# A change to a kernel

A Trainium2 kernel in Tile. Each change is traced through the code before it is run; then its result is given, and at the end why.

## The inputs

From the reference program:

~~~python
D_MODEL = 1024
BATCH = 1
SEQ = 512
DEPTH = 2
HEAD_DIM = 64
A_HEADS = 8
A_KV_HEADS = 2
B_GROUPS = ((128, 1), (512, 4), (2048, 16))
B_HEADS_PER_GROUP = 4
B_HEADS = len(B_GROUPS) * B_HEADS_PER_GROUP
GRID_W = 64
ROPE_THETA = 10000.0
Q_BLOCK = 128
N_EXPERTS = 16
N_GROUPS = 4
EXPERTS_PER_GROUP = N_EXPERTS // N_GROUPS
TOP_K = 2
D_EXPERT = 256
LN_EPS = 1e-5
RMS_EPS = 1e-6
DN_ALPHA = (2.0 * DEPTH) ** 0.25
DN_BETA = (8.0 * DEPTH) ** -0.25
A_Q = A_HEADS * HEAD_DIM
A_KV = A_KV_HEADS * HEAD_DIM
B_W = B_HEADS * HEAD_DIM
B_OUT = B_HEADS_PER_GROUP * HEAD_DIM
N_IN = A_Q + 2 * A_KV + 3 * B_W + 2 * D_MODEL
IN_SPLITS = (A_Q, A_Q + A_KV, A_Q + 2 * A_KV, A_Q + 2 * A_KV + B_W,
             A_Q + 2 * A_KV + 2 * B_W, A_Q + 2 * A_KV + 3 * B_W)
kernel_name = "hybrid_gqa_dilated_moe_encoder"
_drawn_inputs = setup_inputs
def setup_inputs(seed: int = 0) -> dict:
    key = jax.random.key(seed)
    ks = jax.random.split(key, 24)
    f32 = jnp.float32
    n = lambda k, shape, sc: jax.random.normal(k, shape, f32) * sc
    d = D_MODEL
    return {
        "x": n(ks[0], (BATCH, SEQ, d), 1.0),
        "c": n(ks[1], (BATCH, d), 1.0),
        "w_ada": n(ks[2], (DEPTH, d, 6 * d), 0.5 * d ** -0.5),
        "b_ada": n(ks[3], (DEPTH, 6 * d), 0.02),
        "w_in": n(ks[4], (DEPTH, d, N_IN), d ** -0.5),
        "q_norm_g": 1.0 + n(ks[5], (DEPTH, HEAD_DIM), 0.02),
        "k_norm_g": 1.0 + n(ks[6], (DEPTH, HEAD_DIM), 0.02),
        "w_branch_a": n(ks[7], (DEPTH, A_Q, d), A_Q ** -0.5),
        "w_branch_b": n(ks[8], (DEPTH, B_OUT, d), B_OUT ** -0.5),
        "w_out": n(ks[9], (DEPTH, d, d), DN_BETA * d ** -0.5),
        "ln1_g": 1.0 + n(ks[10], (DEPTH, d), 0.02),
        "ln1_b": n(ks[11], (DEPTH, d), 0.02),
        "w_router": n(ks[12], (d, N_EXPERTS), d ** -0.5),
        "router_bias": n(ks[13], (N_EXPERTS,), 0.01),
        "w_exp_gate": n(ks[14], (DEPTH, N_EXPERTS, d, D_EXPERT), d ** -0.5),
        "w_exp_up": n(ks[15], (DEPTH, N_EXPERTS, d, D_EXPERT), d ** -0.5),
        "w_exp_down": n(ks[16], (DEPTH, N_EXPERTS, D_EXPERT, d), DN_BETA * D_EXPERT ** -0.5),
        "ln2_g": 1.0 + n(ks[17], (DEPTH, d), 0.02),
        "ln2_b": n(ks[18], (DEPTH, d), 0.02),
    }
def setup_inputs(seed=0):
    import zlib
    import numpy as np
    out = dict(_drawn_inputs(seed))
    spreads = {}
    factors = {'b_ada': 4.042, 'q_norm_g': 25.739, 'k_norm_g': 25.245, 'router_bias': 3.338}
    for name, (base, spread) in spreads.items():
        noise = np.random.default_rng([zlib.crc32(name.encode()), seed]).standard_normal(out[name].shape)
        drawn = base * np.exp(spread * noise) if base else spread * noise
        out[name] = __import__('jax').numpy.asarray(drawn.astype(out[name].dtype))
    for name, factor in factors.items():
        out[name] = (out[name] * factor).astype(out[name].dtype)
    return out
~~~

## The kernel

This version passes the check below. Parts that the changes do not touch are left out, as marked.

~~~python
from contextlib import ExitStack
import numpy as np
import concourse.bass as bass
import concourse.tile as tile
from concourse import mybir
F32 = mybir.dt.float32
F32R = mybir.dt.float32r
BF16 = mybir.dt.bfloat16
I32 = mybir.dt.int32
AF = mybir.ActivationFunctionType
OP = mybir.AluOpType
X = mybir.AxisListType.X
PSUM = bass.MemoryType.PSUM
DRAM = bass.MemoryType.DRAM
P = 128
S = 512
D = 1024
NT = S // P
DEPTH = 2
HD = 64
NE = 16
NG = 4
CAP = 128
LIM = CAP
ALPHA = float((2.0 * DEPTH) ** 0.25)
LN_EPS = 1e-5
RMS_EPS = 1e-6
FAR = 1.0e6
NEG = -1.0e30
_COLS = {}
def constants():
    parts = []
    off = [0]
    def add(name, a):
        a = np.asarray(a, np.float32).reshape(P, -1)
        _COLS[name] = (off[0], a.shape[1])
        off[0] += a.shape[1]
        parts.append(a)
# ... lines 39 to 42 left out
    row = np.repeat(np.arange(S // 64), 64).astype(np.float32)
    col = np.tile(np.arange(64), S // 64).astype(np.float32)
# ... lines 45 to 51 left out
    slope = np.exp2(-8.0 * np.arange(1, 13) / 12).astype(np.float32)
    def bias(g, dist, valid):
        b = -slope[4 * g:4 * g + 4, None, None] * dist[None].astype(np.float32)
        b = np.where(valid[None], b, np.float32(NEG))
        return b[[0, 2, 1, 3]].transpose(1, 0, 2)
# ... lines 57 to 61 left out
    add("eid", np.tile(np.arange(NE), (P, 1)))
    add("tokv", np.stack([2 * (np.arange(NT)[None, :] * P + p[:, None]) + k for k in range(2)], 1))
    add("enc4", np.tile(4 - np.arange(16) % 4, (P, 1)))
# ... lines 65 to 70 left out
def build(tc, A, out, dbg=None):
    nc = tc.nc
    dbg = dbg or {}
    with ExitStack() as es:
        pool = lambda **k: es.enter_context(tc.tile_pool(**k))
        cst = pool(name="cst", bufs=1)
        wp = pool(name="wp", bufs=2)
        fp = pool(name="fp", bufs=NF4)
        rp = pool(name="rp", bufs=NROW)
        ep = pool(name="ep", bufs=NE8)
        sp = pool(name="sp", bufs=5)
        sm = pool(name="sm", bufs=4)
        ps = pool(name="ps", bufs=1, space=PSUM)
        dr = pool(name="dr", bufs=1, space=DRAM)
        V, ACT, PE, PO, SY = nc.vector, nc.scalar, nc.tensor, nc.gpsimd, nc.sync
        def f4(name, shape, dt=F32):
            return fp.tile([P] + list(shape), dt, tag="f4", name=name)
        def e8(name, shape, dt=F32):
            return ep.tile([P] + list(shape), dt, tag="e8", name=name)
        def sc(name, shape, dt=F32, p=P):
            return sp.tile([p] + list(shape), dt, tag="sc", name=name)
        def small(name, shape, dt=F32, bufs=4, p=P):
            return sm.tile([p] + list(shape), dt, tag=name, name=name, bufs=bufs)
        def pmm(shape, name="mm"):
            return ps.tile(shape, F32, tag="mm", name=name, bufs=2)
        def ptp(shape, name="tp", dt=F32):
            return ps.tile(shape, dt, tag="tp", name=name, bufs=2)
        def pat(shape, name="at"):
            return ps.tile(shape, F32, tag="at", name=name, bufs=4)
        def dump(name, ap, view):
            if name in dbg:
                SY.dma_start(view(dbg[name]), ap)
        csrc = A["consts"]
        ct = {}
        for n in ("ident", "ones", "eid", "tokv", "enc4", "sel", "mhalf"):
            o, w = _COLS[n]
            t = cst.tile([P, w], F32, name="c_" + n)
            ACT.dma_start(t, csrc[:, o:o + w])
            ct[n] = t
        ident, ones = ct["ident"], ct["ones"]
        identr = cst.tile([P, P], F32R, name="identr")
        V.tensor_copy(identr, ident)
        trib = cst.tile([P, P], BF16, name="trib")
        PO.dma_start(trib, csrc[:, _COLS["tri"][0]:_COLS["tri"][0] + P])
        oneb = cst.tile([P, P], BF16, name="oneb")
# ... lines 116 to 119 left out
        tokv = cst.tile([P, 2, NT], I32, name="tokv")
        V.tensor_copy(tokv, ct["tokv"].rearrange("p (k t) -> p k t", k=2))
        farv = cst.tile([P, NE], I32, name="farv")
        V.memset(farv, 1 << 20)
        cond = cst.tile([P, 8], F32, name="cond")
        craw = cst.tile([P, 8], F32, name="craw")
# ... lines 126 to 128 left out
        brows = cst.tile([P, P], F32, name="brows")
        ACT.dma_start(brows[0:96, :], A["b_ada"].rearrange("l (c n) -> (l c) n", n=P))
        wrt = cst.tile([P, 8, NE], F32, name="wrt")
        ACT.dma_start(wrt, A["w_router"].rearrange("(k p) e -> p k e", p=P))
        rbias = cst.tile([P, NE], F32, name="rbias")
        ACT.dma_start(rbias, A["router_bias"][None, :].to_broadcast([P, NE]))
        y2 = dr.tile([2 * S, D], F32, name="y2")
        moddr = {(l, k): dr.tile([1, D], F32, name=f"mod{l}_{k}") for l in range(DEPTH) for k in range(6)}
        xdr = dr.tile([S, D], F32, name="xdr")
        def wraw(src, shape, name="raw"):
            raw = wp.tile([P] + shape, F32, tag="raw", name=name, bufs=NRAW)
            SY.dma_start(raw, src)
            return raw
        def wsplit(src, shape, big=False):
            raw = wraw(src, shape)
            a = shape[0]
            h = a // 2
            hs = []
            if big:
                Hb = e8("wHb", shape, F32R)
                Lb = e8("wLb", shape, F32R)
            for i in range(2):
                s = slice(i * h, (i + 1) * h)
                if big:
                    H, L = Hb[:, s], Lb[:, s]
                else:
                    H = wp.tile([P, h] + shape[1:], F32R, tag="wH", name="wH", bufs=NWH)
                    L = wp.tile([P, h] + shape[1:], F32R, tag="wL", name="wL", bufs=NWH)
                ACT.copy(H, raw[:, s])
                V.tensor_sub(L, raw[:, s], H.bitcast(F32))
                hs.append((H, L))
            return lambda k, c: tuple(z[:, k % h, c] for z in hs[k // h])
        def gemm3(o, ks, lf, rf):
            n = len(ks)
            for i, k in enumerate(ks):
                lH, lL = lf(k)
                rH, rL = rf(k)
                PE.matmul(o, lhsT=lH, rhs=rH, start=(i == 0), stop=False)
                PE.matmul(o, lhsT=lH, rhs=rL, start=False, stop=False)
                PE.matmul(o, lhsT=lL, rhs=rH, start=False, stop=(i == n - 1))
        def row_load(src):
            r = rp.tile([P, D], F32, tag="row", name="row")
            ACT.dma_start(r, src.to_broadcast([P, D]))
            return r
        def ada_acc(l, c):
            acc = sc("acc", [512])
            for h in range(2):
                raw = wraw(A["w_ada"][l, h * 512:(h + 1) * 512, c * 512:(c + 1) * 512]
                           .rearrange("(k p) n -> p k n", p=P), [4, 512], name="araw")
                for k in range(4):
                    ck = cond[:, 4 * h + k:4 * h + k + 1]
                    if h == 0 and k == 0:
                        V.tensor_scalar(acc, raw[:, k, :], ck, None, op0=OP.mult)
                    else:
                        V.scalar_tensor_tensor(acc, raw[:, k, :], ck, acc, op0=OP.mult, op1=OP.add)
            return acc
        def ada_sum(l, c, m):
            acc = ada_acc(l, c)
            p = pmm([P, 512], "adap")
            PE.matmul(p[0:m, :], lhsT=ones[:, 0:m], rhs=acc, start=True, stop=False)
            for i in range(4):
                j = 48 * l + 4 * c + i
                PE.matmul(p[0:m, i * P:(i + 1) * P], lhsT=ident[0:96, j:j + 1].to_broadcast([96, m]), rhs=brows[0:96, :],
                          start=False, stop=(i == 3))
            return p
        def ada_now(l, kind):
            r = rp.tile([P, D], F32, tag="row", name="row")
            for i in range(2):
                p = ada_sum(l, 2 * kind + i, P)
                if kind in (1, 4):
                    V.tensor_scalar(r[:, i * 512:(i + 1) * 512], p, 1.0, None, op0=OP.add)
                else:
                    V.tensor_copy(r[:, i * 512:(i + 1) * 512], p)
            return r
        def ada_later(l, kind, i):
            p = ada_sum(l, 2 * kind + i, 1)
            r = sc("adar", [512])
            if kind in (1, 4):
                V.tensor_scalar(r[0:1, :], p[0:1, :], 1.0, None, op0=OP.add)
            else:
                V.tensor_copy(r[0:1, :], p[0:1, :])
            PO.dma_start(moddr[l, kind][:, i * 512:(i + 1) * 512], r[0:1, :])
        def pool_rsqrt(name, src, eps, mult, n):
            r = small(name, [n])
            PO.tensor_scalar(r, src, mult, eps, op0=OP.mult, op1=OP.add)
            PO.tensor_tensor(r, r, mhalf[:, :n], op=OP.pow)
            return r
        def norm(src, name, g, b):
            st = small("st", [2, 6])
            for i in range(2):
                V.bn_stats(st[:, i, :], src[:, i * 512:(i + 1) * 512])
            mv = small("mv", [2])
            V.bn_aggr(mv, st.rearrange("p a b -> p (a b)"))
            r = pool_rsqrt("rstd", mv[:, 1:2], LN_EPS, 1.0, 1)
            n = f4(name, [D])
            V.scalar_tensor_tensor(n, src, mv[:, 0:1], g, op0=OP.subtract, op1=OP.mult)
            V.scalar_tensor_tensor(n, n, r, b, op0=OP.mult, op1=OP.add)
            return n
        def transposes(src, dst, n, w=P):
            for i in range(n):
                PE.transpose(dst[:, i, :], src(i), ident)
        def split_ps(p, H, L):
            ACT.copy(H, p)
            V.tensor_sub(L, p, H.bitcast(F32))
        def tcols(t):
            return slice(t * P, (t + 1) * P)
        def layer(l, xt):
# ... lines 236 to 252 left out
            def hcol(k, s):
                return hH[k // 2][:, k % 2, s], hL[k // 2][:, k % 2, s]
            def wblk(c):
                return wsplit(w_in[:, c:c + 256].rearrange("(k p) n -> p k n", p=P), [8, 256])
# ... lines 257 to 276 left out
            for b in range(3):
                W = wblk(256 * b)
                for t in range(NT):
                    p = pmm([P, 256])
                    gemm3(p, range(8), lambda k: hcol(k, tcols(t)), lambda k: W(k, slice(0, 256)))
                    if b < 2:
                        ACT.copy(qk[t][:, 256 * b:256 * b + 256], p)
                    else:
                        ACT.copy(qk[t][:, 512:640], p[:, 0:128])
                        ACT.copy(vA[:, t, :], p[:, 128:256])
            todo = [(l, k, i) for k in (2, 3, 4, 5) for i in range(2)]
            if l + 1 < DEPTH:
                todo += [(l + 1, k, i) for k in (1, 0) for i in range(2)]
            def ada_step():
                if todo:
                    ada_later(*todo.pop(0))
            qB, kB, vB = [], [], []
            def perm(ap, g, b):
                if g == 0:
                    return ap[..., tcols(b)]
                return ap.rearrange("p (t c) -> p c t", c=4)[:, b, :]
            def fill_b():
                for g in range(3):
                    qkb = e8("qkB", [4, S])
                    for which, lst in ((0, qB), (1, kB)):
                        W = wblk(768 + 768 * which + 256 * g)
                        dst = qkb[:, 2 * which:2 * which + 2, :]
                        for c in range(2):
                            p = pmm([P, S])
                            gemm3(p, range(8), lambda k: W(k, slice(c * P, (c + 1) * P)),
                                  lambda k: hcol(k, slice(0, S)))
# ... lines 308 to 311 left out
                    W = wblk(2304 + 256 * g)
# ... lines 313 to 330 left out
            def fill_g():
                for j in range(4):
                    dst = e8("gate", [4, S])
                    for b in range(2):
                        W = wblk(3072 + 512 * j + 256 * b)
                        for c in range(2):
                            p = pmm([P, S])
                            gemm3(p, range(8), lambda k: W(k, slice(c * P, (c + 1) * P)), lambda k: hcol(k, slice(0, S)))
                            ACT.copy(dst[:, 2 * b + c, :], p)
                            yield
                        ada_step()
                    gates.append(dst)
            fillb, fillg = fill_b(), fill_g()
            def step(f, n=1):
                for _ in range(n):
                    next(f, None)
# ... lines 347 to 394 left out
            PR, AV = {}, {}
# ... lines 396 to 409 left out
            def a_trans(h, t):
                if t == 0:
                    AV[h] = [rp.tile([P, 2, S], F32, tag="row", name=f"pT{i}") for i in range(2)]
                pT = AV[h]
                pp = PR.pop((h, t))
                p = ptp([P, 4, P])
                transposes(lambda i: pp[:, i * P:(i + 1) * P], p, 4)
                ACT.copy(pT[0][:, :, tcols(t)], p[:, 0:2, :])
                V.tensor_copy(pT[1][:, :, tcols(t)], p[:, 2:4, :])
            def a_out(h):
                kv = h // 4
                pT = AV.pop(h)
                o = 64 * (h % 2)
                if h % 2 == 0:
                    AV["p"] = pat([P, S], "av")
                av = AV["p"]
                for kt in range(NT):
                    PE.matmul(av[o:o + 64, :], lhsT=vA[:, kt, kv * HD:(kv + 1) * HD], rhs=pT[kt // 2][:, kt % 2, :],
                              start=(kt == 0), stop=(kt == NT - 1))
                if h % 2 == 1:
                    ACT.copy(aT[h // 4][:, (h // 2) % 2, :], av)
            units = [(h, t) for h in range(8) for t in range(NT)]
            LAG = 2
# ... lines 433 to 442 left out
            for i in range(4):
                dump(f"aT{l}", aT[i // 2][:, i % 2, :], lambda a: a[i * P:(i + 1) * P])
            step(fillb, 100)
            biasB = []
            for g, w in ((0, 1024), (1, 1024)):
                o = _COLS[f"bias{g}"][0]
                bt = rp.tile([P, w], F32, tag="row", name="biasB")
                ACT.dma_start(bt, csrc[:, o:o + w])
                for q in range(g + 1):
                    biasB.append(bt[:, q * 512:(1024 if g == 0 else q * 512 + 512)].rearrange("p (i k) -> p i k", i=4))
            nmB = small("nmB", [3, NT, 4], bufs=1)
            dB = small("dB", [3, NT, 4], bufs=1)
            oB = []
            for g in range(3):
                oacc = [pat([P, S], f"ob{i}") for i in range(2)]
                for b in range(NT):
                    if g == 0:
                        lo, hi = max(0, P * b - 64), min(S, P * b + 192)
                        w = hi - lo
                        j0 = lo - (P * b - 64)
                    for u in range(2):
                        step(fillg)
                        hs = (u, u + 2)
                        o = 64 * u
                        wid = w if g == 0 else P
                        s = pat([P, 2, 256], "sB")
                        for ii in range(2):
                            lq = perm(qB[g][o:o + 64, ii, :], g, b)
                            rk = kB[g][o:o + 64, ii, lo:hi] if g == 0 else perm(kB[g][o:o + 64, ii, :], g, b)
                            PE.matmul(s[:, ii, 0:wid], lhsT=lq, rhs=rk, start=True, stop=True)
                        z = sc("zB", [2, wid])
                        bs = biasB[g][:, 2 * u:2 * u + 2, j0:j0 + wid] if g == 0 else biasB[g][:, 2 * u:2 * u + 2, :]
                        V.tensor_add(z, s[:, :, 0:wid], bs)
                        V.tensor_reduce(nmB[:, g, b, 2 * u:2 * u + 2], z, axis=X, op=OP.max, negate=True)
                        for ii in range(2):
                            j = 2 * u + ii
                            ACT.activation(z[:, ii, :], z[:, ii, :], AF.Exp, bias=nmB[:, g, b, j:j + 1],
                                           accum_out=dB[:, g, b, j:j + 1])
                        if g == 0:
                            segs = []
                            for sidx in (b, b + 1):
                                slo, shi = max(0, P * sidx - 64), min(S, P * sidx + 64)
                                segs.append((sidx, slo - lo, shi - slo))
                        else:
                            segs = [(b, 0, P)]
                        ns = len(segs)
                        p = ptp([P, 2, ns, P])
                        for ii in range(2):
                            for si, (sidx, c0, cw) in enumerate(segs):
                                PE.transpose(p[0:cw, ii, si, :], z[:, ii, c0:c0 + cw], ident)
                        pT = sc("pTB", [2, ns, P])
                        if all(cw == P for _, _, cw in segs):
                            ACT.copy(pT, p)
                        else:
                            for si, (sidx, c0, cw) in enumerate(segs):
                                ACT.copy(pT[0:cw, :, si, :], p[0:cw, :, si, :])
                        for ii, i in enumerate(hs):
                            for si, (sidx, c0, cw) in enumerate(segs):
                                vt = vB[g][0][0:cw, sidx, i * HD:(i + 1) * HD] if sidx < 4 else vB[g][1][0:cw, i * HD:(i + 1) * HD]
                                PE.matmul(oacc[ii][o:o + 64, tcols(b)], lhsT=vt, rhs=pT[0:cw, ii, si, :],
                                          start=(si == 0), stop=(si == ns - 1))
                ob = f4("oB", [2, S])
                for i in range(2):
                    if g == 0:
                        ACT.copy(ob[:, i, :], oacc[i])
                    else:
                        ACT.copy(ob[:, i, :].rearrange("p (t c) -> p c t", c=4), oacc[i].rearrange("p (c t) -> p c t", c=4))
                oB.append(ob)
            st4 = [[f4(f"st{i}{j}", [2, S])[0:4] for j in range(2)] for i in range(2)]
            rows = [[st4[i][0][:, 0, :], st4[i][0][:, 1, :], st4[i][1][:, 0, :]] for i in range(2)]
            for src, dst in ((nmB, rows[0]), (dB, rows[1])):
                for g in range(3):
                    p = ptp([P, S])
                    for b in range(NT):
                        PE.transpose(perm(p[0:4, :], g, b), src[:, g, b, :], ident)
                    ACT.copy(dst[g], p[0:4, :])
            nM, zt = st4[0][1][:, 1, :], st4[1][1][:, 1, :]
            V.tensor_tensor(nM, rows[0][0], rows[0][1], op=OP.min)
            V.tensor_tensor(nM, nM, rows[0][2], op=OP.min)
            for g in range(3):
                PO.tensor_tensor(rows[0][g], nM, rows[0][g], op=OP.subtract)
                ACT.activation(rows[0][g], rows[0][g], AF.Exp)
                PO.tensor_tensor(rows[1][g], rows[1][g], rows[0][g], op=OP.mult)
            PO.tensor_tensor(zt, rows[1][0], rows[1][1], op=OP.add)
            PO.tensor_tensor(zt, zt, rows[1][2], op=OP.add)
            V.reciprocal(zt, zt)
            for g in range(3):
                PO.tensor_tensor(rows[0][g], rows[0][g], zt, op=OP.mult)
            bH = f4("bH", [2, S], F32R)
            bL = f4("bL", [2, S], F32R)
            for i in range(2):
                for g in range(3):
                    p = pat([P, S], "fb")
                    PE.matmul(p, lhsT=selv[0:4, i, :], rhs=rows[0][g], start=True, stop=True)
                    V.tensor_mul(oB[g][:, i, :], oB[g][:, i, :], p)
                PO.tensor_tensor(oB[0][:, i, :], oB[0][:, i, :], oB[1][:, i, :], op=OP.add)
                V.tensor_add(oB[0][:, i, :], oB[0][:, i, :], oB[2][:, i, :])
                dump(f"bT{l}", oB[0][:, i, :], lambda a: a[i * P:(i + 1) * P])
                ACT.copy(bH[:, i, :], oB[0][:, i, :])
                V.tensor_sub(bL[:, i, :], oB[0][:, i, :], bH[:, i, :].bitcast(F32))
            aH = [f4(f"aH{i}", [2, S], F32R) for i in range(2)]
            aL = [f4(f"aL{i}", [2, S], F32R) for i in range(2)]
            for i in range(2):
                ACT.copy(aH[i], aT[i])
                V.tensor_sub(aL[i], aT[i], aH[i].bitcast(F32))
            step(fillg, 100)
            for j in (0, 2, 1, 3):
                for b in range(2):
                    ACT.activation(gates[j][:, 2 * b:2 * b + 2], gates[j][:, 2 * b:2 * b + 2], AF.Sigmoid)
            mH = [f4(f"mH{i}", [2, S], F32R) for i in range(4)]
            mL = [f4(f"mL{i}", [2, S], F32R) for i in range(4)]
            wa = A["w_branch_a"][l]
            wb = A["w_branch_b"][l]
            WB = None
            for b in range(2):
                WA = wsplit(wa[:, 512 * b:512 * b + 512].rearrange("(k p) n -> p k n", p=P), [4, 512])
                WB = wsplit(wb[:, 512 * b:512 * b + 512].rearrange("(k p) n -> p k n", p=P), [2, 512])
                for c in range(4):
                    cc = slice(c * P, (c + 1) * P)
                    ch = 4 * b + c
                    pa = pmm([P, S])
                    gemm3(pa, range(4), lambda k: WA(k, cc),
                          lambda k: (aH[k // 2][:, k % 2, :], aL[k // 2][:, k % 2, :]))
                    pb = pmm([P, S])
                    gemm3(pb, range(2), lambda k: WB(k, cc),
                          lambda k: (bH[:, k, :], bL[:, k, :]))
                    ga = gates[ch // 4][:, ch % 4, :]
                    gb = gates[2 + ch // 4][:, ch % 4, :]
                    V.tensor_mul(ga, pa, ga)
                    V.tensor_mul(gb, pb, gb)
                    PO.tensor_tensor(ga, ga, gb, op=OP.add)
                    dump(f"mT{l}", ga, lambda a: a[ch * P:(ch + 1) * P])
                    Hm, Lm = mH[ch // 2][:, ch % 2, :], mL[ch // 2][:, ch % 2, :]
                    ACT.copy(Hm, ga)
                    V.tensor_sub(Lm, ga, Hm.bitcast(F32))
            r_g1 = row_load(moddr[l, 2])
            r_g = row_load(A["ln1_g"][l:l + 1, :])
            r_b = row_load(A["ln1_b"][l:l + 1, :])
            xr = []
            for t in range(NT):
                z = f4(f"xr{t}", [D])
                ACT.dma_start(z, (A["x"][0] if l == 0 else xdr)[tcols(t), :])
                ACT.mul(z, z, ALPHA)
                xr.append(z)
            WO = [wsplit(A["w_out"][l][:, 256 * b:256 * b + 256].rearrange("(k p) n -> p k n", p=P), [8, 256], big=(b >= 2))
                  for b in range(4)]
            r_sc2 = row_load(moddr[l, 4])
            r_sh2 = row_load(moddr[l, 3])
            lg = pat([P, NT, NE], "lg")
            h2d = dr.tile([S, D], F32, name=f"h2d{l}")
            x1 = []
            for t in range(NT):
                for b in range(4):
                    cb = slice(256 * b, 256 * b + 256)
                    p = pmm([P, 256])
                    gemm3(p, range(8), lambda k: (mH[k // 2][:, k % 2, tcols(t)], mL[k // 2][:, k % 2, tcols(t)]),
                          lambda k: WO[b](k, slice(0, 256)))
                    y = sc("mix", [256])
                    V.tensor_mul(y, p, r_g1[:, cb])
                    V.tensor_add(xr[t][:, cb], xr[t][:, cb], y)
                n = norm(xr[t], "x1", r_g, r_b)
                dump(f"x1_{l}", n, lambda a: a[tcols(t)])
                x1.append(n)
                n2 = norm(n, "h2", r_sc2, r_sh2)
                dump(f"h2_{l}", n2, lambda a: a[tcols(t)])
                SY.dma_start(h2d[tcols(t), :], n2)
                ACT.mul(n, n, ALPHA)
                hT = f4("h2T", [8, P])
                for q in range(2):
                    p = ptp([P, 4, P])
                    transposes(lambda i: n2[:, (4 * q + i) * P:(4 * q + i + 1) * P], p, 4)
                    ACT.copy(hT[:, 4 * q:4 * q + 4, :], p)
                for k in range(8):
                    PE.matmul(lg[:, t, :], lhsT=hT[:, k, :], rhs=wrt[:, k, :], start=(k == 0), stop=(k == 7))
# ... lines 617 to 621 left out
            NTG = NT * NG
# ... lines 623 to 625 left out
            def first_max(src, n, tag):
                m = rt(tag + "m", [n])
                V.reduce_max(m, src, axis=X)
                e = rt(tag + "e", [n, 4])
                bc = lambda z: z[:, :, None].to_broadcast([P, n, 4])
                V.tensor_tensor(e, src, bc(m), op=OP.is_equal)
                ev = enc4.rearrange("p (a e) -> p a e", e=4)[:, 0:1, :].to_broadcast([P, n, 4])
                V.tensor_mul(e, e, ev)
                r = rt(tag + "r", [n])
                V.reduce_max(r, e, axis=X)
                V.tensor_tensor(e, ev, bc(r), op=OP.is_equal)
                return m, e
# ... lines 638 to 689 left out
            sdr = dr.tile([CAP * NE, 1], I32, name=f"slots{l}")
# ... lines 691 to 708 left out
            with tc.If(rv > LIM):
# ... lines 710 to 716 left out
                with tc.For_i(0, NE, 1) as e:
                    fg = wp.tile([P, 8, 256], F32, tag="raw", name="fg", bufs=NRAW)
                    SY.dma_start(fg, A["w_exp_gate"][l][bass.ds(e, 1)].rearrange("o (k p) n -> p (o k) n", p=P))
                    fu = wp.tile([P, 8, 256], F32, tag="raw", name="fu", bufs=NRAW)
                    SY.dma_start(fu, A["w_exp_up"][l][bass.ds(e, 1)].rearrange("o (k p) n -> p (o k) n", p=P))
                    fd = wp.tile([P, 2, D], F32, tag="raw", name="fd", bufs=NRAW)
                    SY.dma_start(fd, A["w_exp_down"][l][bass.ds(e, 1)].rearrange("o (k p) n -> p (o k) n", p=P))
                    for t in range(NT):
# ... lines 725 to 741 left out
                        transposes(lambda i: a[:, i * P:(i + 1) * P], p, 2)
                        aT2 = sc("faT", [2, P])
                        V.tensor_copy(aT2, p)
                        for j in range(2):
                            js = slice(512 * j, 512 * j + 512)
                            py = pmm([P, 512])
                            for k in range(2):
                                PE.matmul(py, lhsT=aT2[:, k, :], rhs=fd[:, k, js], start=(k == 0), stop=(k == 1))
                            yt = sc("fy", [512])
                            V.tensor_mul(yt, py, r_g2[:, js])
                            V.tensor_add(x1[t][:, js], x1[t][:, js], yt)
# ... lines 753 to 755 left out
            y_ins = []
            XE, XS, WD = {}, {}, {}
            def x_load(e):
                xe = f4("xe", [D])
                PO.memset(xe, 0.0)
                PO.indirect_dma_start(
                    out=xe, out_offset=None, in_=h2d,
                    in_offset=bass.IndirectOffsetOnAxis(ap=tidx[:, e:e + 1], axis=0),
                    bounds_check=S - 1, oob_is_err=False)
                XE[e] = xe
            def x_split(e):
                xe = XE.pop(e)
                xH = f4("xH", [8, P], F32R)
                xL = f4("xL", [8, P], F32R)
                for q in range(2):
                    p = ptp([P, 4, P])
                    transposes(lambda i: xe[:, (4 * q + i) * P:(4 * q + i + 1) * P], p, 4)
                    split_ps(p, xH[:, 4 * q:4 * q + 4, :], xL[:, 4 * q:4 * q + 4, :])
                XS[e] = xH, xL
            def x_up(e):
                xH, xL = XS.pop(e)
                pp = []
                for w in ("w_exp_gate", "w_exp_up"):
                    W = wsplit(A[w][l, e].rearrange("(k p) n -> p k n", p=P), [8, 256])
# ... lines 780 to 785 left out
                W = wsplit(A["w_exp_down"][l, e].rearrange("(k p) n -> p k n", p=P), [2, D], big=True)
# ... lines 787 to 821 left out
            for t in range(NT):
# ... lines 823 to 831 left out
                if l + 1 < DEPTH:
                    SY.dma_start(xdr[tcols(t), :], n)
                else:
                    SY.dma_start(out[0][tcols(t), :], n)
                xo.append(n)
            return xo
        xt = []
        for t in range(NT):
            z = f4(f"x{t}", [D])
            ACT.dma_start(z, A["x"][0][tcols(t), :])
            xt.append(z)
        for l in range(DEPTH):
            xt = layer(l, xt)
NF4 = 17
NE8 = 5
NROW = 5
NRAW = 3
NWH = 4
_INS = ["x", "c", "w_ada", "b_ada", "w_in", "q_norm_g", "k_norm_g", "w_branch_a", "w_branch_b", "w_out",
        "ln1_g", "ln1_b", "w_router", "router_bias", "w_exp_gate", "w_exp_up", "w_exp_down", "ln2_g", "ln2_b"]
def kernel(**inputs):
    import concourse.bacc as bacc
    from concourse.bass_utils import run_bass_kernel_spmd
    nc = bacc.Bacc("TRN2", target_bir_lowering=False, num_devices=1)
    arrays, A = {}, {}
    for name in _INS:
        a = np.ascontiguousarray(inputs[name])
        arrays[f"in_{name}"] = a
        A[name] = nc.dram_tensor(f"in_{name}", a.shape, mybir.dt.from_np(a.dtype), kind="ExternalInput").ap()
    a = constants()
    arrays["in_consts"] = a
    A["consts"] = nc.dram_tensor("in_consts", a.shape, F32, kind="ExternalInput").ap()
    out = nc.dram_tensor("out_0", (1, S, D), F32, kind="ExternalOutput").ap()
    with tile.TileContext(nc) as tc:
        build(tc, A, out)
    r = run_bass_kernel_spmd(nc, [arrays], core_ids=[0])
    return r.results[0]["out_0"]
~~~

## The check

Each version is built for the chip and then run in the instruction-level simulator with its race detector on. The run must end, and the outputs must be finite and agree with the reference within bounds. A version can fail by a data race, a semaphore race, a deadlock, NaN or inf, wrong values, a read of memory that it has not written, or a refusal by the build. The simulator fills memory that was never written with NaN and refuses most reads of bytes that still belong to an earlier tile. Tile gives a tile its slot at its first write; tiles of one tag take their slots in the order in which the code first writes them, while other ready work may be reordered; a deadlock over slots is found when the kernel is built.

## Change 1, to the kernel above

~~~diff
--- before.py
+++ after.py
@@ -142,12 +142,13 @@
         def wsplit(src, shape, big=False):
             raw = wraw(src, shape)
             a = shape[0]
-            h = a // 2
+            h = 512 // shape[1] if shape[1] < 512 else 1
             hs = []
             if big:
+                h = a // 2
                 Hb = e8("wHb", shape, F32R)
                 Lb = e8("wLb", shape, F32R)
-            for i in range(2):
+            for i in range(a // h):
                 s = slice(i * h, (i + 1) * h)
                 if big:
                     H, L = Hb[:, s], Lb[:, s]
@@ -171,43 +172,48 @@
             ACT.dma_start(r, src.to_broadcast([P, D]))
             return r
         def ada_acc(l, c):
-            acc = sc("acc", [512])
-            for h in range(2):
-                raw = wraw(A["w_ada"][l, h * 512:(h + 1) * 512, c * 512:(c + 1) * 512]
-                           .rearrange("(k p) n -> p k n", p=P), [4, 512], name="araw")
-                for k in range(4):
-                    ck = cond[:, 4 * h + k:4 * h + k + 1]
+            acc = sp.tile([P, 512], F32, tag="acc", name="acc", bufs=2)
+            for h in range(4):
+                raw = wp.tile([P, 2, 512], F32, tag="araw", name="araw", bufs=NARAW)
+                SY.dma_start(raw, A["w_ada"][l, h * 256:(h + 1) * 256, c * 512:(c + 1) * 512]
+                             .rearrange("(k p) n -> p k n", p=P))
+                for k in range(2):
+                    ck = cond[:, 2 * h + k:2 * h + k + 1]
                     if h == 0 and k == 0:
                         V.tensor_scalar(acc, raw[:, k, :], ck, None, op0=OP.mult)
                     else:
                         V.scalar_tensor_tensor(acc, raw[:, k, :], ck, acc, op0=OP.mult, op1=OP.add)
             return acc
-        def ada_sum(l, c, m):
-            acc = ada_acc(l, c)
-            p = pmm([P, 512], "adap")
-            PE.matmul(p[0:m, :], lhsT=ones[:, 0:m], rhs=acc, start=True, stop=False)
+        def ada_bias(p, l, c, m):
             for i in range(4):
                 j = 48 * l + 4 * c + i
                 PE.matmul(p[0:m, i * P:(i + 1) * P], lhsT=ident[0:96, j:j + 1].to_broadcast([96, m]), rhs=brows[0:96, :],
                           start=False, stop=(i == 3))
+        def ada_put(l, c, p):
+            r = sc("adar", [512])
+            V.tensor_scalar(r[0:1, :], p[0:1, :], 1.0 if c // 2 in (1, 4) else 0.0, None, op0=OP.add)
+            PO.dma_start(moddr[l, c // 2][:, (c % 2) * 512:(c % 2) * 512 + 512], r[0:1, :])
+        def ada_sum(l, c, acc, m):
+            p = pmm([P, 512], "adap")
+            PE.matmul(p[0:m, :], lhsT=ones[:, 0:m], rhs=acc, start=True, stop=False)
+            ada_bias(p, l, c, m)
             return p
         def ada_now(l, kind):
             r = rp.tile([P, D], F32, tag="row", name="row")
             for i in range(2):
-                p = ada_sum(l, 2 * kind + i, P)
-                if kind in (1, 4):
-                    V.tensor_scalar(r[:, i * 512:(i + 1) * 512], p, 1.0, None, op0=OP.add)
-                else:
-                    V.tensor_copy(r[:, i * 512:(i + 1) * 512], p)
+                p = ada_sum(l, 2 * kind + i, ada_acc(l, 2 * kind + i), P)
+                V.tensor_scalar(r[:, i * 512:(i + 1) * 512], p, 1.0 if kind in (1, 4) else 0.0, None, op0=OP.add)
             return r
-        def ada_later(l, kind, i):
-            p = ada_sum(l, 2 * kind + i, 1)
-            r = sc("adar", [512])
-            if kind in (1, 4):
-                V.tensor_scalar(r[0:1, :], p[0:1, :], 1.0, None, op0=OP.add)
-            else:
-                V.tensor_copy(r[0:1, :], p[0:1, :])
-            PO.dma_start(moddr[l, kind][:, i * 512:(i + 1) * 512], r[0:1, :])
+        def ada_pe(l, c):
+            p = pmm([P, 512], "adap")
+            for h in range(2):
+                raw = wraw(A["w_ada"][l, h * 512:(h + 1) * 512, c * 512:(c + 1) * 512]
+                           .rearrange("(k p) n -> p k n", p=P), [4, 512], name="praw")
+                for k in range(4):
+                    PE.matmul(p[0:1, :], lhsT=cond[:, 4 * h + k:4 * h + k + 1], rhs=raw[:, k, :],
+                              start=(h == 0 and k == 0), stop=False)
+            ada_bias(p, l, c, 1)
+            ada_put(l, c, p)
         def pool_rsqrt(name, src, eps, mult, n):
             r = small(name, [n])
             PO.tensor_scalar(r, src, mult, eps, op0=OP.mult, op1=OP.add)
@@ -284,12 +290,15 @@
                     else:
                         ACT.copy(qk[t][:, 512:640], p[:, 0:128])
                         ACT.copy(vA[:, t, :], p[:, 128:256])
-            todo = [(l, k, i) for k in (2, 3, 4, 5) for i in range(2)]
-            if l + 1 < DEPTH:
-                todo += [(l + 1, k, i) for k in (1, 0) for i in range(2)]
+            todo = list(ADA[l])
+            done = []
             def ada_step():
+                acc = ada_acc(l, todo[0]) if todo else None
+                if done:
+                    c, prev = done.pop()
+                    ada_put(l, c, ada_sum(l, c, prev, 1))
                 if todo:
-                    ada_later(*todo.pop(0))
+                    done.append((todo.pop(0), acc))
             qB, kB, vB = [], [], []
             def perm(ap, g, b):
                 if g == 0:
@@ -453,62 +462,78 @@
             nmB = small("nmB", [3, NT, 4], bufs=1)
             dB = small("dB", [3, NT, 4], bufs=1)
             oB = []
-            for g in range(3):
-                oacc = [pat([P, S], f"ob{i}") for i in range(2)]
-                for b in range(NT):
-                    if g == 0:
-                        lo, hi = max(0, P * b - 64), min(S, P * b + 192)
-                        w = hi - lo
-                        j0 = lo - (P * b - 64)
-                    for u in range(2):
-                        step(fillg)
-                        hs = (u, u + 2)
-                        o = 64 * u
-                        wid = w if g == 0 else P
-                        s = pat([P, 2, 256], "sB")
-                        for ii in range(2):
-                            lq = perm(qB[g][o:o + 64, ii, :], g, b)
-                            rk = kB[g][o:o + 64, ii, lo:hi] if g == 0 else perm(kB[g][o:o + 64, ii, :], g, b)
-                            PE.matmul(s[:, ii, 0:wid], lhsT=lq, rhs=rk, start=True, stop=True)
-                        z = sc("zB", [2, wid])
-                        bs = biasB[g][:, 2 * u:2 * u + 2, j0:j0 + wid] if g == 0 else biasB[g][:, 2 * u:2 * u + 2, :]
-                        V.tensor_add(z, s[:, :, 0:wid], bs)
-                        V.tensor_reduce(nmB[:, g, b, 2 * u:2 * u + 2], z, axis=X, op=OP.max, negate=True)
-                        for ii in range(2):
-                            j = 2 * u + ii
-                            ACT.activation(z[:, ii, :], z[:, ii, :], AF.Exp, bias=nmB[:, g, b, j:j + 1],
-                                           accum_out=dB[:, g, b, j:j + 1])
+            PB, OB = {}, {}
+            def b_segs(g, b):
+                if g:
+                    return [(b, 0, P)]
+                lo = max(0, P * b - 64)
+                r = []
+                for z in (b, b + 1):
+                    a0, a1 = max(0, P * z - 64), min(S, P * z + 64)
+                    r.append((z, a0 - lo, a1 - a0))
+                return r
+            def b_scores(g, b, u):
+                o = 64 * u
+                if g == 0:
+                    lo, hi = max(0, P * b - 64), min(S, P * b + 192)
+                    wid, j0 = hi - lo, lo - (P * b - 64)
+                else:
+                    wid, j0 = P, 0
+                s = pat([P, 2, 256], "sB")
+                for ii in range(2):
+                    lq = perm(qB[g][o:o + 64, ii, :], g, b)
+                    rk = kB[g][o:o + 64, ii, lo:hi] if g == 0 else perm(kB[g][o:o + 64, ii, :], g, b)
+                    PE.matmul(s[:, ii, 0:wid], lhsT=lq, rhs=rk, start=True, stop=True)
+                z = sc("zB", [2, wid])
+                V.tensor_add(z, s[:, :, 0:wid], biasB[g][:, 2 * u:2 * u + 2, j0:j0 + wid])
+                V.tensor_reduce(nmB[:, g, b, 2 * u:2 * u + 2], z, axis=X, op=OP.max, negate=True)
+                for ii in range(2):
+                    j = 2 * u + ii
+                    ACT.activation(z[:, ii, :], z[:, ii, :], AF.Exp, bias=nmB[:, g, b, j:j + 1],
+                                   accum_out=dB[:, g, b, j:j + 1])
+                PB[g, b, u] = z
+            def b_out(g, b, u):
+                z = PB.pop((g, b, u))
+                segs = b_segs(g, b)
+                ns = len(segs)
+                o = 64 * u
+                if b == 0 and u == 0:
+                    OB[g] = [pat([P, S], f"ob{i}") for i in range(2)]
+                p = ptp([P, 2, ns, P])
+                for ii in range(2):
+                    for si, (sidx, c0, cw) in enumerate(segs):
+                        PE.transpose(p[0:cw, ii, si, :], z[:, ii, c0:c0 + cw], ident)
+                pT = sc("pTB", [2, ns, P])
+                if all(cw == P for _, _, cw in segs):
+                    ACT.copy(pT, p)
+                else:
+                    for si, (sidx, c0, cw) in enumerate(segs):
+                        ACT.copy(pT[0:cw, :, si, :], p[0:cw, :, si, :])
+                for ii in range(2):
+                    i = u + 2 * ii
+                    for si, (sidx, c0, cw) in enumerate(segs):
+                        vt = vB[g][0][0:cw, sidx, i * HD:(i + 1) * HD] if sidx < 4 else vB[g][1][0:cw, i * HD:(i + 1) * HD]
+                        PE.matmul(OB[g][ii][o:o + 64, tcols(b)], lhsT=vt, rhs=pT[0:cw, ii, si, :],
+                                  start=(si == 0), stop=(si == ns - 1))
+                if b == NT - 1 and u == 1:
+                    ob = f4("oB", [2, S])
+                    for i in range(2):
                         if g == 0:
-                            segs = []
-                            for sidx in (b, b + 1):
-                                slo, shi = max(0, P * sidx - 64), min(S, P * sidx + 64)
-                                segs.append((sidx, slo - lo, shi - slo))
+                            ACT.copy(ob[:, i, :], OB[g][i])
                         else:
-                            segs = [(b, 0, P)]
-                        ns = len(segs)
-                        p = ptp([P, 2, ns, P])
-                        for ii in range(2):
-                            for si, (sidx, c0, cw) in enumerate(segs):
-                                PE.transpose(p[0:cw, ii, si, :], z[:, ii, c0:c0 + cw], ident)
-                        pT = sc("pTB", [2, ns, P])
-                        if all(cw == P for _, _, cw in segs):
-                            ACT.copy(pT, p)
-                        else:
-                            for si, (sidx, c0, cw) in enumerate(segs):
-                                ACT.copy(pT[0:cw, :, si, :], p[0:cw, :, si, :])
-                        for ii, i in enumerate(hs):
-                            for si, (sidx, c0, cw) in enumerate(segs):
-                                vt = vB[g][0][0:cw, sidx, i * HD:(i + 1) * HD] if sidx < 4 else vB[g][1][0:cw, i * HD:(i + 1) * HD]
-                                PE.matmul(oacc[ii][o:o + 64, tcols(b)], lhsT=vt, rhs=pT[0:cw, ii, si, :],
-                                          start=(si == 0), stop=(si == ns - 1))
-                ob = f4("oB", [2, S])
-                for i in range(2):
-                    if g == 0:
-                        ACT.copy(ob[:, i, :], oacc[i])
-                    else:
-                        ACT.copy(ob[:, i, :].rearrange("p (t c) -> p c t", c=4), oacc[i].rearrange("p (c t) -> p c t", c=4))
-                oB.append(ob)
-            st4 = [[f4(f"st{i}{j}", [2, S])[0:4] for j in range(2)] for i in range(2)]
+                            ACT.copy(ob[:, i, :].rearrange("p (t c) -> p c t", c=4),
+                                     OB[g][i].rearrange("p (c t) -> p c t", c=4))
+                    oB.append(ob)
+            units = [(g, b, u) for g in range(3) for b in range(NT) for u in range(2)]
+            LAG = 2
+            for i in range(len(units) + LAG):
+                if i < len(units):
+                    b_scores(*units[i])
+                if i % 2 == 1:
+                    step(fillg)
+                if i >= LAG:
+                    b_out(*units[i - LAG])
+            st4 = [[rp.tile([P, 2, S], F32, tag="row", name=f"st{i}{j}")[0:4] for j in range(2)] for i in range(2)]
             rows = [[st4[i][0][:, 0, :], st4[i][0][:, 1, :], st4[i][1][:, 0, :]] for i in range(2)]
             for src, dst in ((nmB, rows[0]), (dB, rows[1])):
                 for g in range(3):
@@ -528,6 +553,24 @@
             V.reciprocal(zt, zt)
             for g in range(3):
                 PO.tensor_tensor(rows[0][g], rows[0][g], zt, op=OP.mult)
+            aH = [f4(f"aH{i}", [2, S], F32R) for i in range(2)]
+            aL = [f4(f"aL{i}", [2, S], F32R) for i in range(2)]
+            for i in range(2):
+                ACT.copy(aH[i], aT[i])
+                V.tensor_sub(aL[i], aT[i], aH[i].bitcast(F32))
+            step(fillg, 100)
+            for j in (0, 2, 1, 3):
+                for b in range(2):
+                    ACT.activation(gates[j][:, 2 * b:2 * b + 2], gates[j][:, 2 * b:2 * b + 2], AF.Sigmoid)
+            wa = A["w_branch_a"][l]
+            wb = A["w_branch_b"][l]
+            for b in range(2):
+                WA = wsplit(wa[:, 512 * b:512 * b + 512].rearrange("(k p) n -> p k n", p=P), [4, 512])
+                for c in range(4):
+                    p = pmm([P, S])
+                    gemm3(p, range(4), lambda k: WA(k, slice(c * P, (c + 1) * P)),
+                          lambda k: (aH[k // 2][:, k % 2, :], aL[k // 2][:, k % 2, :]))
+                    V.tensor_mul(gates[b][:, c, :], p, gates[b][:, c, :])
             bH = f4("bH", [2, S], F32R)
             bL = f4("bL", [2, S], F32R)
             for i in range(2):
@@ -540,36 +583,16 @@
                 dump(f"bT{l}", oB[0][:, i, :], lambda a: a[i * P:(i + 1) * P])
                 ACT.copy(bH[:, i, :], oB[0][:, i, :])
                 V.tensor_sub(bL[:, i, :], oB[0][:, i, :], bH[:, i, :].bitcast(F32))
-            aH = [f4(f"aH{i}", [2, S], F32R) for i in range(2)]
-            aL = [f4(f"aL{i}", [2, S], F32R) for i in range(2)]
-            for i in range(2):
-                ACT.copy(aH[i], aT[i])
-                V.tensor_sub(aL[i], aT[i], aH[i].bitcast(F32))
-            step(fillg, 100)
-            for j in (0, 2, 1, 3):
-                for b in range(2):
-                    ACT.activation(gates[j][:, 2 * b:2 * b + 2], gates[j][:, 2 * b:2 * b + 2], AF.Sigmoid)
             mH = [f4(f"mH{i}", [2, S], F32R) for i in range(4)]
             mL = [f4(f"mL{i}", [2, S], F32R) for i in range(4)]
-            wa = A["w_branch_a"][l]
-            wb = A["w_branch_b"][l]
-            WB = None
             for b in range(2):
-                WA = wsplit(wa[:, 512 * b:512 * b + 512].rearrange("(k p) n -> p k n", p=P), [4, 512])
                 WB = wsplit(wb[:, 512 * b:512 * b + 512].rearrange("(k p) n -> p k n", p=P), [2, 512])
                 for c in range(4):
-                    cc = slice(c * P, (c + 1) * P)
                     ch = 4 * b + c
-                    pa = pmm([P, S])
-                    gemm3(pa, range(4), lambda k: WA(k, cc),
-                          lambda k: (aH[k // 2][:, k % 2, :], aL[k // 2][:, k % 2, :]))
-                    pb = pmm([P, S])
-                    gemm3(pb, range(2), lambda k: WB(k, cc),
-                          lambda k: (bH[:, k, :], bL[:, k, :]))
-                    ga = gates[ch // 4][:, ch % 4, :]
-                    gb = gates[2 + ch // 4][:, ch % 4, :]
-                    V.tensor_mul(ga, pa, ga)
-                    V.tensor_mul(gb, pb, gb)
+                    p = pmm([P, S])
+                    gemm3(p, range(2), lambda k: WB(k, slice(c * P, (c + 1) * P)), lambda k: (bH[:, k, :], bL[:, k, :]))
+                    ga, gb = gates[b][:, c, :], gates[2 + b][:, c, :]
+                    V.tensor_mul(gb, p, gb)
                     PO.tensor_tensor(ga, ga, gb, op=OP.add)
                     dump(f"mT{l}", ga, lambda a: a[ch * P:(ch + 1) * P])
                     Hm, Lm = mH[ch // 2][:, ch % 2, :], mL[ch // 2][:, ch % 2, :]
@@ -591,15 +614,19 @@
             lg = pat([P, NT, NE], "lg")
             h2d = dr.tile([S, D], F32, name=f"h2d{l}")
             x1 = []
+            def out_block(t, b):
+                cb = slice(256 * b, 256 * b + 256)
+                p = pmm([P, 256])
+                gemm3(p, range(8), lambda k: (mH[k // 2][:, k % 2, tcols(t)], mL[k // 2][:, k % 2, tcols(t)]),
+                      lambda k: WO[b](k, slice(0, 256)))
+                y = sc("mix", [256])
+                V.tensor_mul(y, p, r_g1[:, cb])
+                V.tensor_add(xr[t][:, cb], xr[t][:, cb], y)
             for t in range(NT):
-                for b in range(4):
-                    cb = slice(256 * b, 256 * b + 256)
-                    p = pmm([P, 256])
-                    gemm3(p, range(8), lambda k: (mH[k // 2][:, k % 2, tcols(t)], mL[k // 2][:, k % 2, tcols(t)]),
-                          lambda k: WO[b](k, slice(0, 256)))
-                    y = sc("mix", [256])
-                    V.tensor_mul(y, p, r_g1[:, cb])
-                    V.tensor_add(xr[t][:, cb], xr[t][:, cb], y)
+                out_block(t, 0)
+            for t in range(NT):
+                for b in range(1, 4):
+                    out_block(t, b)
                 n = norm(xr[t], "x1", r_g, r_b)
                 dump(f"x1_{l}", n, lambda a: a[tcols(t)])
                 x1.append(n)
@@ -753,6 +780,9 @@
                     sh = small("ovs", [NT, NE], bufs=1)
                     V.tensor_copy(sh[:, :, 0:NE - 1], ovf[:, :, 1:NE])
                     V.tensor_copy(ovf[:, :, 0:NE - 1], sh[:, :, 0:NE - 1])
+            if l + 1 < DEPTH:
+                for c in ADA_GAP:
+                    ada_pe(l + 1, c)
             y_ins = []
             XE, XS, WD = {}, {}, {}
             def x_load(e):
@@ -842,11 +872,14 @@
             xt.append(z)
         for l in range(DEPTH):
             xt = layer(l, xt)
-NF4 = 17
+NF4 = 16
 NE8 = 5
 NROW = 5
 NRAW = 3
-NWH = 4
+NARAW = 2
+ADA_GAP = (2, 3, 0, 1, 4, 5, 8)
+ADA = ((4, 5, 8, 9, 6, 7, 10, 11), (9, 6, 7, 10, 11))
+NWH = 6
 _INS = ["x", "c", "w_ada", "b_ada", "w_in", "q_norm_g", "k_norm_g", "w_branch_a", "w_branch_b", "w_out",
         "ln1_g", "ln1_b", "w_router", "router_bias", "w_exp_gate", "w_exp_up", "w_exp_down", "ln2_g", "ln2_b"]
 def kernel(**inputs):
~~~

### Trace

1. Hunks in order.
   - `wsplit`: piece height `h`, piece count `a // h`, tags `wH`/`wL`.
   - `ada_acc`: own tags `acc` (2) and `araw` (`NARAW` 2), four quarter loads.
   - `ada_bias`, `ada_put`, `ada_sum`, `ada_now`, `ada_pe`: split and new helpers on `mm`, `raw`, `sc`.
   - `ada_step`: list `ADA[l]`, one-step lag through `done`.
   - Dilated branch: `b_scores`/`b_out` with `LAG = 2`, `at`/`tp`/`sc` tags; `fillg` stepped every second trip; `st4` moved from `f4` to `row`.
   - `aH`/`aL`, the rest of `fillg`, the sigmoids and the WA products move ahead of `bH`.
   - WB products run alone.
   - `out_block(t, 0)` for all t goes first.
   - `ada_pe` for `ADA_GAP` before the experts.
   - Constants: `NF4` 16, `NWH` 6, and the new names.

2. `wsplit` indexing. Shape [8,256]: h = 512//256 = 2, 4 pieces of [2,256]. [4,512]: h = 1, 4 pieces. [2,512]: h = 1, 2 pieces. The big cases [8,256] and [2,D] reset h to 4 and 1 before the loop, so `a // h` is 2. The lookup `hs[k // h]` with `k % h` covers k = 0, 3 and 7 as (0,0), (1,1), (3,1). Every slice that is read has been written.

3. Space, per partition. `wH` and `wL` were 4 slots × 4096 × 2 = 32768 and become 6 × 2048 × 2 = 24576: −8192. `f4` loses one slot: −4096. `araw` adds 2 × 4096 = 8192; `acc` adds 2 × 2048 = 4096. The net is 0 bytes. `sc` stays at 640 floats and `row` at 1024. PSUM tags stay at 2 + 2 + 4 banks.

4. Do six `wH` slots suffice? A single W holds 4, and the next W may take 2 before waiting. `WO` is the hard case: `WO[0]` and `WO[1]` are not big and need 8 pieces. `ACT.copy(H, ...)` for `WO[1]` piece 2 waits until `WO[0]` piece 0 is released, whose last reader is `out_block(3, 0)`. That block needs `mH`, `mL`, `WO[0]`, `r_g1`, `xr`, an `mm` bank and a `mix` slot, and nothing from `WO[1]`. Ready work may pass the waiting copy, so the four `out_block(t, 0)` calls run and free four pieces. The old t-major order would have needed all 8 at once; `out_block(t, 0)` in its own loop removes that cycle. The raw tiles fit three slots: raw 3 takes raw 0's place. `wHb`/`wLb` for blocks 2 and 3 take four of the five `e8` slots after the gates are released.

5. `x_up`: its consumer lines are partly left out. `W` is rebound on each pass and results gather in `pp`, so nothing printed keeps both weights live.

6. `ada_acc` arithmetic. Rows `h*256 + 128k + p` pair with `cond[:, 2 * h + k]`; h = 3, k = 1 gives row 896 and column 7. That matches the old 4h+k mapping. The first write is the `op0=OP.mult` at h = k = 0. `acc` has at most two live tiles: the new one and the one held in `done`.

7. `ada_put`: kind is c//2, half is c%2, and 1.0 is added for kinds 1 and 4. Columns 4, 5 go to kind 2 and 8, 9 to kind 4, as before. The `sc` tile is written and read on row 0 only.

8. Does every modulation row get written before its read? Layer 0 lists 4,5,8,9,6,7,10,11: kinds 2 to 5 complete. Layer 1 gets 2,3,0,1,4,5,8 from the gap and 9,6,7,10,11 from `ADA[1]`: all twelve columns. The lag means 8 entries need 9 `ada_step` calls. `fill_g` prints 4 × 2 = 8; further calls can only be in left-out lines such as those of `fill_b`. The passing version popped 12 entries in layer 0, one a call, and layer 1 needs the last four, so at least 12 calls' worth of stepping existed. Where the four other calls stand is not printed, but nothing printed contradicts their running before `row_load(moddr[l, 2])`. Some doubt stays here.

9. `ada_pe`: fp32 stationary `cond[:, j:j+1]` and fp32 moving [128,512] give a [1,512] output, one bank. Start is set only at h = k = 0; the bias matmuls cover four column blocks with `start=False`, the last with stop. As the Trainium skill's PSUM page states, bits are cleared over the bank by the first matmul and later ones add where the bit is set. Every column was written by the first matmul, so each bias adds. Only partition 0 is read.

10. `b_segs`: b = 0 gives (0,0,64), (1,64,128); b = 3 with lo = 320 gives (3,0,128), (4,128,64). Both equal the old values. For g > 0, `j0 = 0` and `wid = P` select all of the 128-wide `biasB[g]`.

11. `at` slots. Trips 0 to 2 write s0, s1, s2, then trip 2 writes OB[0][0] and OB[0][1]; each s frees after `V.tensor_add(z, ...)`. At the group boundary, trip 9 runs `b_out(0,3,1)` and copies OB[0] out; trip 10 first writes OB[1]. Only two OB tiles are held at once, and two slots always circulate for scores. The last trips, 24 and 25, only drain.

12. `sc` slots with the lag: z(i−2), z(i−1), z(i), possibly `adar`, and `pTB`: five of five. z(i−2) frees once its transposes finish, and `adar` frees after its DMA, neither needing a later slot.

13. `e8`: three `qkB` plus four gates against five slots. Gate 2 starts at trip 17, while `qkB` 0 had its last score at trip 7. Gate 3 starts at trip 25, and `qkB` 1 ended at trip 15. Thirteen of the 16 yields fall in the loop and `step(fillg, 100)` finishes the rest before the sigmoids.

14. `f4` with 16 slots. The left-out lines hide part of the early count. If `aT` and `vB` are in `f4`, late group 2 has `hH`/`hL` 8, `aT` 2, `vB` 3, `oB` 3 = 16. The moved `aH`/`aL` come before the last `fillg` steps, which still read `hH`. 8 + 2 + 3 plus `aH0`, `aL0` is 15; `aT[0]` then frees, and `aH1`, `aL1` reach 16. It fits, and `fillg` needs no `f4` slot, so a wait would resolve. The old peak of 17 included the four `st4` tiles. Later, `mH`/`mL` 8, four of `xr`/`x1` plus one, `h2` and `h2T` reach 15.

15. `row`: `biasB` 2 plus `st4` 4 is 6 against 5. `biasB` tiles end with the scores, which precede the `nmB` transposes that fill `st4`. The following five row loads wait for the `fb` matmuls, which need none of them. Partitions 0 to 3 alone are written and read.

16. WA and WB products: old `gates[ch // 4][:, ch % 4, :]` with ch = 4b + c is `gates[b][:, c, :]`; `gates[2 + b]` likewise. The product is stored in the gate before `PO.tensor_tensor(ga, ga, gb, op=OP.add)`, and GpSimd touches SBUF only.

17. Weighing. No printed line gives a cycle, a stale read or a value change. The riskiest new access is `WO[1]`'s pieces over six slots, closed by `out_block(t, 0)` in a loop of its own. The remaining exposure is the unseen `ada_step` count and the unseen `f4` users. The forecast is a pass.

Verdict before the run: it passes the check (chance of passing: 80 in 100).

### Result

The version passed the check.

## Why change 1 passed

A near version deadlocked:

~~~text
DeadlockException: Deadlock detected!
Tile acc_8659 (needed by I-8662, InstTensorScalarPtr from kernel.py::183) is waiting for a slot of tag 'acc' (without tag= or offset=, a tile's tag is its name) of pool 'sp' (bufs=2); all of that tag's slots are held by acc_8279, acc_8423.
Tile araw_8668 (needed by I-8669, InstDMACopy from kernel.py::178) is waiting for a slot of tag 'araw' (without tag= or offset=, a tile's tag is its name) of pool 'wp' (bufs=2); all of that tag's slots are held by araw_8660, araw_8664.
[cut]
~~~

From that version to this one:

~~~diff
--- before.py
+++ after.py
@@ -615,13 +615,17 @@
             h2d = dr.tile([S, D], F32, name=f"h2d{l}")
             x1 = []
+            def out_block(t, b):
+                cb = slice(256 * b, 256 * b + 256)
+                p = pmm([P, 256])
+                gemm3(p, range(8), lambda k: (mH[k // 2][:, k % 2, tcols(t)], mL[k // 2][:, k % 2, tcols(t)]),
+                      lambda k: WO[b](k, slice(0, 256)))
+                y = sc("mix", [256])
+                V.tensor_mul(y, p, r_g1[:, cb])
+                V.tensor_add(xr[t][:, cb], xr[t][:, cb], y)
             for t in range(NT):
-                for b in range(4):
-                    cb = slice(256 * b, 256 * b + 256)
-                    p = pmm([P, 256])
-                    gemm3(p, range(8), lambda k: (mH[k // 2][:, k % 2, tcols(t)], mL[k // 2][:, k % 2, tcols(t)]),
-                          lambda k: WO[b](k, slice(0, 256)))
-                    y = sc("mix", [256])
-                    V.tensor_mul(y, p, r_g1[:, cb])
-                    V.tensor_add(xr[t][:, cb], xr[t][:, cb], y)
+                out_block(t, 0)
+            for t in range(NT):
+                for b in range(1, 4):
+                    out_block(t, b)
                 n = norm(xr[t], "x1", r_g, r_b)
                 dump(f"x1_{l}", n, lambda a: a[tcols(t)])
~~~

The riskiest place is `WO`. Its first two blocks are not big, so with the new `h` each is cut into four `wH`/`wL` pieces: eight pieces, against `NWH = 6`. The old kernel cut each into two, and its four slots held all four.

In the near version the code went through b inside t. `out_block(0, 1)`'s work needed all four pieces of `WO[1]`, but only two slots were left. `WO[0]`'s pieces were still owed to t = 1, 2 and 3. Those products could not overtake, because `mm` has only two slots and tiles of `mm` and `sc` are first written in code order. That closes a cycle.

Now `out_block(t, 0)` runs for every t first. Of `WO` it reads only `WO[0]`, so its four pieces come free and the last two pieces of `WO[1]` get slots. `WO[2]` and `WO[3]` use `e8`.

The rule comes from the check's statement on slots. The two versions differ only in this loop order. The printed part of the message names `acc` and `araw`, both filled in `ada_acc`, and not `wH`. Those are likely later loads, held up behind the stuck products; the rest is cut. A deadlock found at build gives no program to run.

On a chip. No chip run of this version is shown, and a pass in the simulator leaves that open.

The trace in hindsight. The forecast was right. Step 4 decided it: eight pieces against six slots, and `WO[0]`'s last reader `out_block(3, 0)` needing nothing from `WO[1]`. The near version's run bears out its remark on the old t-major order. Three side remarks are false, though none touches the verdict. Step 14 says that the old peak of 17 included the `st4` tiles, but the old loop called `step(fillg)` 24 times for 16 yields, so `hH` and `hL` had had their last read before `st4` was filled; 17 is only the old `NF4`. Its new count of 16 also keeps all three `vB` beside three `oB`, although each `vB[g]` is last read in its own group, so it is too high. Step 15 says that the five later row loads wait for the `fb` matmuls, but one of the five slots is free beside the four `st4` tiles, and the two tiles of `st4[1]` are last read by the sum into `zt` and by the product with `zt`, before those matmuls; only two loads must wait for them.

Step 8 rested on `ada_step` calls in left-out lines, step 14 on guessed `f4` users, step 5 on the hidden consumers in `x_up`, and step 13 on no hidden earlier `fillg` steps. The pass settles that slots and modulation rows suffice in this build; the individual counts remain unprinted.

To carry over. When a change cuts weights into more, smaller slots, count the pieces of all blocks that one loop keeps live together, and find each piece's last reader. If they exceed the slots, that reader must be able to run before any product that needs the waiting piece.
